# A change to a kernel

A Trainium2 kernel in raw Bass. Each change is traced through the code before it is run; then its result is given, and at the end why.

## The inputs

From the reference program:

~~~python
D_MODEL = 1024
BATCH = 1
SEQ = 256
DEPTH = 1
CHUNK = 64
D_MIX = D_MODEL
N_GROUPS = 4
GROUP_W = D_MIX // N_GROUPS
HEAD_DIM = 64
FOX_HEADS = GROUP_W // HEAD_DIM
FOX_DH = HEAD_DIM
Q_BLOCK = 128
FOX_BIAS_INIT = 2.0
GDN_HEADS = GROUP_W // HEAD_DIM
GDN_DK = HEAD_DIM
GDN_DV = HEAD_DIM
GDN_CONV = 4
HG_HEADS = GROUP_W // HEAD_DIM
HG_DK = HEAD_DIM
HG_DV = HEAD_DIM
HG_KW = HG_HEADS * HG_DK
GLA_HEADS = GROUP_W // HEAD_DIM
GLA_DV = HEAD_DIM
GLA_DK = HEAD_DIM // 2
GLA_KW = GLA_HEADS * GLA_DK
GLA_RANK = 16
GLA_NORM = 16.0
LA_BLOCK = 16
D_FF = ((8 * D_MODEL // 3 + 255) // 256) * 256
FFN_CONV = 3
EPS = 1e-6
IN_SIZES = (
    3 * GROUP_W, FOX_HEADS,
    3 * GROUP_W, GDN_HEADS, GDN_HEADS, GROUP_W,
    HG_KW, HG_KW, GROUP_W, GROUP_W,
    2 * GLA_KW, GROUP_W, GLA_RANK, GROUP_W,
)
IN_COLS = sum(IN_SIZES)
DEPTH_2 = 2
N_A_LAYERS = DEPTH_2 // 2
N_B_LAYERS = DEPTH_2 - N_A_LAYERS
CONV_WIDTH = 3
N_HEADS = 8
HEAD_DIM_2 = D_MODEL // (2 * N_HEADS)
def setup_inputs(seed=0):
    out = dict(first_inputs(seed))
    for name, value in second_inputs(seed + 1).items():
        if name != "x":
            out[name + "_2"] = value
    return out
def setup_inputs(seed=0):
    import zlib
    import numpy as np
    out = dict(_drawn_inputs(seed))
    spreads = {}
    factors = {'fox_b_f': 67.952, 'gla_b_gk': 3.324, 'ffn_conv_b': 2.87, 'g_pre_ple_2': 4.64}
    for name, (base, spread) in spreads.items():
        noise = np.random.default_rng([zlib.crc32(name.encode()), seed]).standard_normal(out[name].shape)
        drawn = base * np.exp(spread * noise) if base else spread * noise
        out[name] = jnp.asarray(drawn.astype(out[name].dtype))
    for name, factor in factors.items():
        out[name] = (out[name] * factor).astype(out[name].dtype)
    return out
~~~

## The kernel

This version passes the check below. Parts that the changes do not touch are left out, as marked.

~~~python
import math
from contextlib import ExitStack
import numpy as np
import concourse.bass as bass
from concourse import mybir
F = mybir.dt.float32
R = mybir.dt.float32r
I32 = mybir.dt.int32
ALU = mybir.AluOpType
ACT = mybir.ActivationFunctionType
AX = mybir.AxisListType.X
P = 128
TOK = 256
TT = TOK // P
D = 1024
KC = D // P
BLK = 2048
RING = 3
EPS = 1e-6
# ... lines 20 to 93 left out
def build(nc, weights, small_in, x_in, masks_in, ident_in, channel_in, row_in, w_gk_in, p_in, table_in,
# ... lines 95 to 98 left out
    with ExitStack() as ctx:
        sems = {}
        def sem(name):
            if name not in sems:
                sems[name] = ctx.enter_context(nc.semaphore(name))
            return sems[name]
# ... lines 105 to 110 left out
        xn = sb("xn", [P, TT, D])
# ... lines 112 to 128 left out
        zeros_r = sb("zeros_r", [P, 512], R)
        arena_offset = -(-nc.sbuf_base // 32) * 32
        arena_store = sb("arena", [P, ARENA])
        arena = {"at": 0, "n": 0}
# ... lines 133 to 209 left out
        PS = ctx.enter_context(nc.psum_tensor("PS", [P, 8, 512], F))
# ... lines 211 to 245 left out
        v_tok = place([P, TT, D])
        bias_t = place([P, N_HEADS, TOK])
        lg1 = [place([P, 2, TOK]) for _ in range(2)]
        lg0 = [place([P, 2, P]) for _ in range(2)]
        at_w = [place([P, 3, P]) for _ in range(2)]
# ... lines 251 to 254 left out
        att_stat = [place([P, 16]) for _ in range(2)]
# ... lines 256 to 295 left out
        def rows_of_chunk(c):
            return slice(c * CHUNK, (c + 1) * CHUNK)
        def gram_bank(b, t, h, c):
            at = (u_of(t, h) % 4) * CHUNK
            return PS[rows_of_chunk(c), b + h % 2, at:at + CHUNK]
        QUARTERS = [slice(HALF * q, HALF * (q + 1)) for q in range(4)]
        def block_at(b, u, rows):
            return PS[rows, b, u * HALF:(u + 1) * HALF]
        def chunk_bank(b, u, c):
            return PS[rows_of_chunk(c), b + c, u * CHUNK:(u + 1) * CHUNK]
        def bank_of_block(n):
            return {3: 7, 4: 6}.get(n, 4 + n % 2)
        def projected(engine, what):
            n = BLOCK_OF[what]
            engine.wait_ge(sem(f"proj_bank_read{n % 2}"), n // 2 + 1)
        ALL_UNITS = [(t, h) for t in range(TT) for h in range(HEADS)]
        def th(v):
            return v.rearrange("p t h -> p (t h)")
        raw_loaded = [sem(f"raw_loaded{s}") for s in range(RING)]
        hi_ready, lo_ready, block_used = sem("hi_ready"), sem("lo_ready"), sem("block_used")
        bank_summed, x_chunk = sem("bank_summed"), sem("x_chunk")
        hi_chunk, lo_chunk = sem("hi_chunk"), sem("lo_chunk")
        def once(event):
            for group, events in ONCE.items():
                if event in events:
                    return sem(group), events.index(event) + 1
        def bank_sum(u, i):
            return sum(SUMS_OF_ROW[:u]) + i
        def y_square(q, i):
            return sum(SQUARES_OF_POST[:q]) + i
        def y_sum(q, i=1):
# ... lines 327 to 333 stand in the diff
            return KC * (p + (p > 5)) + c + 1
        block = ctx.enter_context(nc.Block())
        @block.sync
        def _(sp):
            sp.dma_start(channel[:, 0:KC], channel_in[:, 0:KC]).then_inc(sem("gains_loaded"), 16)
            for b in range(4):
                sp.dma_start(x[:, 2 * b:2 * b + 2, :], x_in[:, 2 * b:2 * b + 2, :]).then_inc(sem(f"x_loaded{b}"), 16)
                quarter = slice(b * BLK // 4, (b + 1) * BLK // 4)
                sp.dma_start(raw[:, 1, quarter], weights[0][:, quarter]) \
                    .then_inc(sem(f"x_loaded{b}") if b < 3 else raw_loaded[1], 16)
                if b == 0:
                    sp.dma_start(raw[:, 0, 0:KC * SMALL], small_in).then_inc(raw_loaded[0], 16)
            for half, done in enumerate((sem("half_loaded"), raw_loaded[2])):
                part = slice(half * BLK // 2, (half + 1) * BLK // 2)
                sp.dma_start(raw[:, 2, part], weights[1][:, part]).then_inc(done, 16)
            sp.dma_start(ident[:, :], ident_in).then_inc(sem("ident_and_channel"), 16)
            sp.dma_start(channel[:, KC:N_PC], channel_in[:, KC:N_PC]).then_inc(sem("ident_and_channel"), 16)
            def weights_in(n):
                sp.wait_ge(lo_ready, n - RING + 1)
                sp.dma_start(raw[:, n % RING, :], weights[n - 1]).then_inc(raw_loaded[n % RING], 16)
            def weights_in_pieces(n):
                sp.wait_ge(lo_ready, n - RING + 1)
                for piece in range(3):
                    rows = slice(32 * piece, 32 * piece + 32)
                    sp.dma_start(raw[rows, n % RING, :], weights[n - 1][rows]).then_inc(sem("piece_loaded"), 16)
                    pieces[0] += 1
                    sp.wait_ge(sem("piece_loaded"), 16 * pieces[0])
                sp.dma_start(raw[96:P, n % RING, :], weights[n - 1][96:P]).then_inc(raw_loaded[n % RING], 16)
            pieces = [0]
            sp.dma_start(w_gk, w_gk_in).then_inc(sem("ident_and_channel"), 16)
            weights_in(3)
# ... lines 365 to 379 left out
                weights_in(n)
            for b in range(4):
                t, half = divmod(b, 2)
                sp.wait_ge(x_chunk, 7 * KC + b + 1)
                sp.dma_start(out[t * P:(t + 1) * P, half * 512:(half + 1) * 512], by_quarter[:, b, :]).then_inc(sem("stored"), 16)
            sp.wait_ge(sem("stored"), 16 * 4)
        @block.gpsimd
        def _(pool):
            own, count = sem("pool_own"), [0]
            def link(ins):
                count[0] += 1
                ins.then_inc(own, 1)
                pool.wait_ge(own, count[0])
            pool.memset(eps[:, :], EPS).then_inc(once("eps_set")[0], 1)
            pool.memset(ones[:, :], 1.0).then_inc(once("ones_set")[0], 1)
            pool.memset(zeros_r[:, :].bitcast(F), 0.0).then_inc(once("zeros")[0], 1)
            pool.wait_ge(sem("mix_done"), 1)
            link(pool.memset(table, NEG))
            pool.dma_start(table[0:BIAS_ROWS - 1, :], table_in).then_inc(sem("table_loaded"), 16)
            pool.dma_start(onehot, onehot_in).then_inc(sem("table_loaded"), 16)
            pool.dma_start(p_tok, p_in[0]).then_inc(sem("p_loaded"), 16)
            pool.wait_ge(*once("bias_rows"))
            pool.dma_start(bias_dram, bias_row).then_inc(sem("bias_stored"), 16)
            pool.wait_ge(sem("bias_stored"), 16)
            every_key = bass.AP(tensor=bias_dram.tensor, offset=0, ap=[[0, P], [1, PER_KEY]])
            pool.dma_start(bias_by_key, every_key).then_inc(sem("bias_stored"), 16)
            pool.wait_ge(sem("bias_stored"), 2 * 16)
            toeplitz = bass.AP(tensor=bias_by_key.tensor, offset=P - 1, ap=[[PER_KEY - 1, P], [N_DIST, N_HEADS], [1, TOK]])
            pool.dma_start(bias_t, toeplitz).then_inc(sem("bias_loaded"), 16)
            pool.wait_ge(sem("p_split"), 1)
# ... lines 410 to 415 stand in the diff
                return pe.matmul(o, lhs, rhs, start=start, stop=stop)
            def block_ready(n):
                pe.wait_ge(hi_ready, n + 1)
                pe.wait_ge(lo_ready, n + 1)
            def columns(n0, slot, bank, operand, channel_major=True, middle=(), chunks=None):
                block_ready(n0)
                a_hi, a_lo = operand
                for f in range(2):
                    if f == 1:
                        for piece in middle:
                            piece()
                    for k in range(KC):
                        if chunks is not None and f == 0:
                            pe.wait_ge(lo_chunk, chunks + k)
                        if channel_major:
                            at = k * 256 + f * P
                            ws_hi, ws_lo = w_hi[:, slot, at:at + P], w_lo[:, slot, at:at + P]
                            o = PS[:, bank, f * TOK:(f + 1) * TOK]
                            mm(o, ws_hi, a_hi[:, k, :], k == 0, False)
                            mm(o, ws_hi, a_lo[:, k, :], False, False)
                            last = mm(o, ws_lo, a_hi[:, k, :], False, k == KC - 1)
                        else:
                            tok = slice(f * P, (f + 1) * P)
                            at = slice(k * 256, (k + 1) * 256)
                            ws_hi, ws_lo = w_hi[:, slot, at], w_lo[:, slot, at]
                            o = PS[:, bank, f * 256:(f + 1) * 256]
                            mm(o, a_hi[:, k, tok], ws_hi, k == 0, False)
                            mm(o, a_hi[:, k, tok], ws_lo, False, False)
                            last = mm(o, a_lo[:, k, tok], ws_hi, False, k == KC - 1)
                last.then_inc(block_used, 1)
# ... lines 446 to 454 left out
            def add(o, lhs, rhs, start=False, stop=False):
                return pe.matmul(o, lhs, rhs, start=start, stop=stop, skip_group_check=True)
# ... lines 457 to 503 left out
                    pe.wait_ge(lo_ready, n0 + 1)
                    part(w_lo, False)
                    middle()
                    part(w_hi, True, last=True).then_inc(block_used, 1)
                else:
                    part(w_hi, True)
                    middle()
                    pe.wait_ge(lo_ready, n0 + 1)
                    part(w_lo, False, last=True).then_inc(block_used, 1)
            def channel_rows(n0, slot, operand, k0, first, final, bank_of=lambda c: c // 2, signal=True, at_chunk=None,
                             order=range(KC), signals=(1, 3, 5)):
                block_ready(n0)
                a_hi, a_lo = operand
                for c in order:
                    if at_chunk:
                        at_chunk(c)
                    o = PS[:, bank_of(c), (c % 2) * TOK:(c % 2 + 1) * TOK]
                    for kk in range(2):
                        at = kk * D + c * P
                        ws_hi, ws_lo = w_hi[:, slot, at:at + P], w_lo[:, slot, at:at + P]
                        add(o, ws_hi, a_hi[:, k0 + kk, :], first and kk == 0 and c % 2 == 0)
                        add(o, ws_hi, a_lo[:, k0 + kk, :])
                        last = add(o, ws_lo, a_hi[:, k0 + kk, :], False, final and kk == 1)
                    if final and signal and c in signals:
                        last.then_inc(bank_summed, 1)
                last.then_inc(block_used, 1)
            def last_rows(n, operand, q, k0=6):
                def seven(c):
                    if c == 7:
                        pe.wait_ge(sem("y_squares"), y_square(q, 1))
                channel_rows(n, n % RING, operand, k0, False, True, at_chunk=seven, order=SIX_FIRST, signals=(6, 1, 3, 5))
# ... lines 535 to 540 stand in the diff
                pe.wait_ge(sem("x_sum"), p + 1)
                last = add(PS[:, bank, 0:TOK], ones[:, :], total[:, 0:TOK], True, True)
                if by_token:
                    for t in range(TT):
                        last = add(PS[:, bank, TOK + 2 * t:TOK + 2 * t + 2], total[:, t * P:(t + 1) * P], ones[:, 0:2], False, True)
                last.then_inc(sem("x_ms"), 1)
            def mean_of_rounded(p, bank):
                pe.wait_ge(sem("x_sum"), p + 1)
                add(PS[:, bank, 0:TOK], ones_r[:, :], sum_hi[:, :], True)
                add(PS[:, bank, 0:TOK], ones_r[:, :], sum_lo[:, :], False, True).then_inc(sem("x_ms"), 1)
            def mean_of_y(q):
                o = PS[:, 7, 0:TOK]
                pe.wait_ge(sem("y_sum"), y_sum(q))
                if q in (1, 4):
                    add(o, ones[:, :], sum_y[:, 0:TOK], True, True).then_inc(sem("y_ms"), 1)
                    return
                add(o, ones[:, :], sum_y[:, 0:TOK], True)
                pe.wait_ge(sem("y_squares"), y_square(q, 5))
                add(o, ones[:, :], sq4[:, 3, TOK:512])
                pe.wait_ge(sem("y_sum"), y_sum(q, 2))
                add(o, ones[:, :], sum_y[:, TOK:512], False, True).then_inc(sem("y_ms"), 1)
# ... lines 562 to 568 stand in the diff
                chunk = lambda c: sq4[:, c // 2, (c % 2) * TOK:(c % 2 + 1) * TOK]
                for c in range(KC):
                    if c < 6:
                        pe.wait_ge(sem("y_squares"), y_square(q, c // 2 + 1))
                    else:
                        pe.wait_ge(sem("last_y_squares"), c - 5)
                    last = add(o, ones[:, :], chunk(c), c == 0, c == KC - 1)
                last.then_inc(sem("y_ms"), 1)
            def last_layer(p, q):
                def token_major(slot, operand, k0, b, bank, first, final, high=True, low=True):
                    t, half = divmod(b, 2)
                    tok = slice(t * P, (t + 1) * P)
                    o = PS[:, bank, :]
                    for kk in range(2):
                        at = slice(kk * D + half * 512, kk * D + (half + 1) * 512)
                        hi, lo = (a[:, k0 + kk, tok] for a in operand)
                        if high:
                            add(o, hi, w_hi[:, slot, at], first and kk == 0)
                            last = add(o, lo, w_hi[:, slot, at])
                        if low:
                            last = add(o, hi, w_lo[:, slot, at], False, final and kk == 1)
                    return last
                n = STEP["ple_proj1"]
                block_ready(n)
                for b in range(4):
                    if b == 1:
                        mean_of_y(q)
                    if b == 3:
                        pe.wait_ge(sem("y_rstd"), q + 1)
                    last = token_major(n % RING, (p_hi, p_lo), 0, b, 4 + b, True, True)
                last.then_inc(block_used, 1)
# ... lines 600 to 990 left out
            keep_busy(13, 4)
# ... lines 992 to 1107 left out
            pe.wait_ge(sem("sc_gc"), 4)
            for j in range(4):
                n = STEP["sc_out"] + j
                pe.wait_ge(sem("sc_hidden"), j + 1)
                if j < 3:
                    channel_rows(n, n % RING, (act_hi, act_lo), 2 * j, j == 0, False)
            last_rows(n, (act_hi, act_lo), 0)
            mean_of_y(0)
            def ffn_and_ple(layer, p, q):
                ffn(1 + layer, p)
                pe.wait_ge(sem("p_split"), layer + 1)
                if layer == 1:
                    last_layer(p, q)
                    return
                def mean_and_last_chunks(c):
                    if c == 2:
                        mean_of_y(q)
                    if c == 6:
                        pe.wait_ge(sem("y_rstd"), q + 1)
                n = STEP[f"ple_proj{layer}"]
                channel_rows(n, n % RING, (p_hi, p_lo), 0, True, True, lambda c: 4 + c // 2, False, mean_and_last_chunks)
                def y_read(c):
                    if c % 2 == 0:
                        pe.wait_ge(sem("y_scaled"), T_PARTS * q + 2 + c // 2)
                for j in range(4):
                    n = STEP[f"ple_gate{layer}"] + j
                    pe.wait_ge(hi_chunk, hi_at(p + 1, 2 * j + 1))
                    pe.wait_ge(lo_chunk, chunk_at(p + 1, 2 * j + 1))
                    channel_rows(n, n % RING, (h_hi, h_lo), 2 * j, j == 0, j == 3, at_chunk=y_read if j == 0 else None)
                    if j == 2:
# ... lines 1138 to 1144 stand in the diff
                if h:
                    pe.wait_ge(sem("logits_read"), h)
                for m in range(2):
                    r = slice(64 * m, 64 * m + 64)
                    mm(PS[:, 6 + m, 0:TOK], q_t[r, h, P:TOK], k_t[r, h, :])
                    last = mm(PS[:, 6 + m, TOK:TOK + P], q_t[r, h, 0:P], k_t[r, h, 0:P])
                last.then_inc(sem("logits"), 1)
            def turn_weights(h):
                if h == 6:
                    pe.wait_ge(sem("logits_read"), 8)
                if 2 <= h < 6:
                    pe.wait_ge(sem("att_copied"), h - 1)
                pe.wait_ge(sem("att_weights"), h + 1)
                bank = h % 2 if h < 6 else h
                for j in range(3):
                    last = pe.transpose(PS[:, bank, j * P:(j + 1) * P], at_w[h % 2][:, (2, 0, 1)[j], :], ident[:, :])
                last.then_inc(sem("att_turned"), 1)
            head_bank = (2, 2, 5, 4)
            mean_bank = (3, 3, 6, 7)
            def heads_out(j):
                pe.wait_ge(sem("v_read"), max(j + 1, (0, 0, 3, 4)[j]))
                pe.wait_ge(sem("att_copied"), 2 * j + 2)
                if j == 1:
                    pe.wait_ge(sem("heads_normed"), 1)
                for hh in range(2):
                    h = 2 * j + hh
                    o = PS[:, head_bank[j], hh * TOK:(hh + 1) * TOK]
                    add(o, v_tok[:, 0, h * P:(h + 1) * P], at_wt[:, h % 4, 0:2, :].rearrange("p j n -> p (j n)"), hh == 0)
                    last = add(o[:, P:TOK], v_tok[:, 1, h * P:(h + 1) * P], at_wt[:, h % 4, 2, :], False, True)
                last.then_inc(sem("heads_out"), 1)
# ... lines 1175 to 1192 left out
            for j, (what, _) in enumerate(ATT_ORDER):
# ... lines 1194 to 1225 left out
        def _(act):
            own, count = sem("act_own"), [0]
            def mark(ins):
                count[0] += 1
                ins.then_inc(own, 1)
            def link(ins):
                mark(ins)
                act.wait_ge(own, count[0])
# ... lines 1234 to 1295 left out
            def rstd_x(p, bank, dst, squared=None):
# ... lines 1297 to 1299 left out
                for part in parts:
                    n = part.shape[1]
                    mark(act.activation(part, PS[:, bank, at:at + n], ACT.Ln, scale=1.0 / D, bias=eps[:, :]))
# ... lines 1303 to 1310 left out
            def squares_of_y(u, q, n_used):
                act.wait_ge(bank_summed, bank_sum(u, 1))
                act.activation(sq4[:, 3, 0:TOK], PS[:, 3, 0:TOK], ACT.Square).then_inc(sem("y_squares"), 1)
                for b in range(3):
                    act.wait_ge(bank_summed, bank_sum(u, b + 2))
                    act.activation(sq4[:, b, :], PS[:, b, :], ACT.Square).then_inc(sem("y_squares"), 1)
                act.wait_ge(block_used, n_used)
                act.activation(sq4[:, 3, TOK:512], PS[:, 3, TOK:512], ACT.Square).then_inc(sem("y_squares"), 1)
# ... lines 1319 to 1323 left out
            def rstd_y(q):
                act.wait_ge(sem("y_ms"), q + 1)
                link(act.activation(r_y, PS[:, 7, 0:TOK], ACT.Ln, scale=1.0 / D, bias=eps[:, :]))
                act.activation(r_y, r_y, ACT.Exp, scale=-0.5).then_inc(sem("y_rstd"), 1)
# ... lines 1328 to 1353 left out
            def gates():
# ... lines 1355 to 1361 left out
                link(act.activation(gate_l, gate_z, ACT.Abs))
                link(act.activation(gate_l, gate_l, ACT.Exp, scale=-1.0))
                act.activation(gate_l, gate_l, ACT.Ln, bias=1.0)
# ... lines 1365 to 1378 left out
            def log_sigmoid(dst, k):
                s = sq[:, (k - 1) * 512:(k - 1) * 512 + dst.shape[1] * dst.shape[2]].rearrange("p (t n) -> p t n", t=TT)
                link(act.activation(s, dst, ACT.Abs))
                link(act.activation(s, s, ACT.Exp, scale=-1.0))
                act.activation(s, s, ACT.Ln, bias=1.0).then_inc(sem("logits_ln"), 1)
# ... lines 1384 to 1399 left out
            def rstd16(ready, done, scale, n=16):
                act.wait_ge(*once(ready))
                s = stat[:, 8:8 + n]
                link(act.activation(s, s, ACT.Ln, scale=scale, bias=eps[:, :]))
# ... lines 1404 to 1433 left out
            def heads_rstd(k):
                act.wait_ge(sem("group_sums"), k + 1)
                s = stat[:, 8:24]
                link(act.activation(s, s, ACT.Ln, scale=1.0 / DH, bias=eps[:, :]))
# ... lines 1438 to 1456 left out
            def fox_exps(r):
                act.wait_ge(sem("fox_max"), 2 * (r + 1))
                for hh in range(2):
                    h = 2 * r + hh
                    act.activation(probs0[:, h, :], PS[:, 6 + hh, 2 * P:3 * P], ACT.Exp, bias=stat[:, 24 + h:25 + h],
                                   accum_out=stat[:, 32 + h:33 + h]).then_inc(sem("fox_probs"), 1)
                    act.activation(probs1[:, h, :], PS[:, 6 + hh, 0:TOK], ACT.Exp, bias=stat[:, 28 + h:29 + h],
# ... lines 1464 to 1572 left out
            def ffn(f, p):
# ... lines 1574 to 1577 left out
                def last_tap(dst, src, q, half, ready):
                    for c in range(2):
# ... lines 1580 to 1582 left out
                        ins = act.activation(dst[:, c, :], src[:, c, :], ACT.Identity, scale=w, bias=b)
# ... lines 1584 to 1691 left out
                act.activation(proj_67, PS[:, 7, :], ACT.Copy).then_inc(sem("proj_copied"), 1)
                ahead(n + 1)
                ahead(n + 2)
                first_operand(5, 2)
                rstd_x(p + 1, 7, r_x[:, 0:TOK])
                act.preload_act_table_set("sigmoid_and_others")
                z = (s_gate, hidden, y_gate, y_up)
                def sigmoid(part):
                    act.wait_ge(sem("ple_z"), part + 1)
                    v = flat(z[part]) if part < 3 else z[3][:, part - 3, :]
                    act.activation(v, v, ACT.Sigmoid).then_inc(sem("gate_sigmoid"), 1)
                sigmoid(0)
                sigmoid(1)
                product_squares(0)
                sigmoid(2)
                product_squares(1)
                sigmoid(3)
                sigmoid(4)
                product_squares(2)
                act.preload_act_table_set(TABLES)
                rstd_y(q + 1)
            def proj_copy(b):
                act.activation(by_quarter[:, b, :], PS[:, 4 + b, :], ACT.Copy).then_inc(sem("proj_copied"), 1)
            def last_products(q):
                z = (s_gate, hidden, y_gate, y_up)
                def gate_sigmoid(b):
                    act.wait_ge(bank_summed, bank_sum(7, b + 1))
                    at = TOK + 2 * (b // 2)
                    act.activation(flat(z[b]), PS[:, b, :], ACT.Sigmoid, scale=r_x[:, at:at + 1]).then_inc(sem("gate_sigmoid"), 1)
                def square(b):
# ... lines 1722 to 1732 stand in the diff
                gate_sigmoid(1)
                square(0)
                square(1)
                gate_sigmoid(2)
# ... lines 1737 to 1745 stand in the diff
            ffn_and_ple(0, 3, 1)
            def query_hi(c):
                act.activation(h_hi[:, c, :], x[:, c, :], ACT.Identity, scale=ch("pre_mix1", c)).then_inc(sem("query_hi"), 1)
            a0 = STEP["att"]
            ahead(a0)
            prepare_led(5, query_hi)
            def soften(h):
                act.wait_ge(sem("logits_read"), h + 1)
                a, l1, l0 = att_stat[h % 2], lg1[h % 2], lg0[h % 2]
                for m in range(2):
                    act.activation(l1[:, m, :], l1[:, m, :], ACT.Exp, scale=-1.0, bias=a[:, m:m + 1], accum_out=a[:, 4 + m:5 + m])
                    ins = act.activation(l0[:, m, :], l0[:, m, :], ACT.Exp, scale=-1.0, bias=a[:, 2 + m:3 + m],
                                         accum_out=a[:, 6 + m:7 + m])
                ins.then_inc(sem("att_exp"), 1)
            def copy_weights(h):
                act.wait_ge(sem("att_turned"), h + 1)
                if h >= 4:
                    act.wait_ge(sem("heads_out"), h // 2 - 1)
                bank = h % 2 if h < 6 else h
                act.activation(flat(at_wt[:, h % 4, :, :]), PS[:, bank, 0:384], ACT.Copy).then_inc(sem("att_copied"), 1)
            def values(j):
                idx = ATT_ORDER.index(("v", j))
                act.wait_ge(block_used, a0 + idx + 1)
                for t in range(TT):
                    ins = act.activation(v_tok[:, t, 256 * j:256 * j + 256], PS[:, ATT_BANK[idx], t * 256:(t + 1) * 256], ACT.Copy,
                                         scale=r_x[:, TOK + 2 * t:TOK + 2 * t + 1])
                ins.then_inc(sem("v_read"), 1)
            def head_squares(j):
                act.wait_ge(sem("heads_out"), j + 1)
                act.activation(head_sq[:, j % 2, 0, :], PS[:, (2, 2, 5, 4)[j], :], ACT.Square)
                act.activation(sq4[:, j, :], PS[:, (2, 2, 5, 4)[j], :], ACT.Square).then_inc(sem("head_squares"), 1)
            def head_rstd(j):
                act.wait_ge(sem("head_ms"), j + 1)
                s = sq4[:, j, :]
                link(act.activation(s, PS[:, (3, 3, 6, 7)[j], :], ACT.Ln, scale=1.0 / P, bias=eps[:, :]))
# ... lines 1781 to 1843 left out
        def _(dve):
            own, count = sem("dve_own"), [0]
            def mark(ins):
                count[0] += 1
                ins.then_inc(own, 1)
            def settle():
                dve.wait_ge(own, count[0])
            def link(ins):
                mark(ins)
                settle()
            def signal(which, n=1):
                settle()
                dve.sem_inc(which, n)
            tt, ts, stt = dve.tensor_tensor, dve.tensor_scalar, dve.scalar_tensor_tensor
# ... lines 1858 to 1864 left out
            def chunk_lo(p, c):
                hi, lo = operand_of(p)
                dve.wait_ge(hi_chunk, hi_at(p, c))
                stt(lo[:, c, :], x[:, c, :], ch(PREP[p], c), hi[:, c, :].bitcast(F), ALU.mult, ALU.subtract) \
                    .then_inc(lo_chunk, 1)
            def sum_of_three(p, dst):
                dve.wait_ge(sem("x_squares"), 4 * p + 2)
                link(tt(dst, sq4[:, 0, :], sq4[:, 1, :], ALU.add))
                dve.wait_ge(sem("x_squares"), 4 * p + 3)
                link(tt(dst, dst, sq4[:, 2, :], ALU.add))
# ... lines 1875 to 1877 left out
            def fold_sum(dst):
                settle()
                tt(dst[:, 0:TOK], dst[:, 0:TOK], dst[:, TOK:512], ALU.add).then_inc(sem("x_sum"), 1)
            def fold_rounded(dst):
                settle()
                near, far = dst[:, 0:TOK], dst[:, TOK:512]
                mark(tt(sum_hi[:, :], near, far, ALU.add))
                link(tt(near, near, far, ALU.add))
# ... lines 1886 to 1917 left out
            def sigmoid_rest(v):
                link(ts(v, v, 1.0, None, ALU.add))
# ... lines 1920 to 1925 left out
            def gates():
                dve.wait_ge(*once("gates_exp"))
                mark(stt(lf, gate_z[:, :, 0:4], 0.0, gate_l[:, :, 0:4], ALU.min, ALU.subtract))
                mark(stt(gd, gate_z[:, :, 4:8], 0.0, gate_l[:, :, 4:8], ALU.max, ALU.add))
                mark(ts(beta, beta, 1.0, None, ALU.add))
                settle()
                mark(ts(nlf, lf, -1.0, None, ALU.mult))
                mark(dve.reciprocal(beta, beta))
                mark(tt(ngd, gd, ea.rearrange("p (o n) -> p o n", o=1).to_broadcast([P, TT, 4]), ALU.mult))
                settle()
                ts(gd, ngd, -1.0, None, ALU.mult).then_inc(once("gates_ready")[0], 1)
            def gate_parts():
# ... lines 1938 to 1940 left out
                settle()
                mark(tt(nlf_lo[:, :, :], nlf, nlf_hi[:, :, :].bitcast(F), ALU.subtract))
                mark(tt(ngd_lo[:, :, :], ngd, ngd_hi[:, :, :].bitcast(F), ALU.subtract))
                settle()
# ... lines 1945 to 1949 left out
            def gk_logs():
# ... lines 1951 to 1953 left out
                link(stt(la[:, :, 2, :], la[:, :, 2, :], 0.0, s, ALU.min, ALU.subtract))
                mark(ts(la[:, :, 2, :], la[:, :, 2, :], 1.0 / 16.0, None, ALU.mult))
# ... lines 1956 to 1962 left out
            def gdn_taps(s, n):
# ... lines 1964 to 1966 left out
                for d in range(1, 4):
                    for f in range(2):
                        dst = chm[:, 2 * s + f, d:TOK]
                        mark(stt(dst, PS[:, bank_of_block(n), f * TOK:(f + 1) * TOK - d], ch("gdn_conv", (3 - d) * 6 + 2 * s + f),
                                 dst, ALU.mult, ALU.add))
                    settle()
# ... lines 1973 to 1978 left out
            def gla_queries_and_keys():
                n = BLOCK_OF["gla_qk"]
                dve.wait_ge(block_used, n + 1)
                stt(chm[:, 8, :], PS[:, 4 + n % 2, 0:TOK], 32.0 ** -0.5, r_1, ALU.mult, ALU.mult)
# ... lines 1983 to 1987 left out
            def gdn_norms():
                dve.wait_ge(*once("gdn_rstd"))
                link(ts(stat[:, 8:16], stat[:, 8:16], DH ** -0.5, None, ALU.mult))
# ... lines 1991 to 1995 left out
                settle()
# ... lines 1997 to 2004 left out
                settle()
            def gdn_grams():
                dve.wait_ge(*once("decay"))
                for t, h in ALL_UNITS:
                    u = u_of(t, h)
                    mark(stt(mt_gd[:, u, :], PS[:, u // 4, (u % 4) * CHUNK:(u % 4 + 1) * CHUNK], beta[:, t, h:h + 1], dec_t[:, u, :],
                             ALU.mult, ALU.mult))
                settle()
            def gdn_a_qk():
                dve.wait_ge(*once("qk_gram"))
                for t, h in ALL_UNITS:
                    u = u_of(t, h)
                    mark(stt(a_qk[:, u, :], PS[:, 6 + u // 4, (u % 4) * CHUNK:(u % 4 + 1) * CHUNK], beta[:, t, h:h + 1], dec_t[:, u, :],
                             ALU.mult, ALU.mult))
                settle()
            def gdn_first_inverse():
                mark(tt(inv_t, mt_gd[:, :, 0:HALF], units(block_mask("pair_t_even"), 8), ALU.mult))
                mark(tt(pair_t_odd, mt_gd[:, :, HALF:CHUNK], units(block_mask("pair_t_odd"), 8), ALU.mult))
                settle()
                tt(c_t, mt_gd, units(packed(1), 8), ALU.mult).then_inc(sem("ct_ready"), 1)
                link(tt(inv_t, units(block_mask("eye"), 8), inv_t, ALU.subtract))
# ... lines 2026 to 2031 left out
            def gdn_xcx(lv):
# ... lines 2033 to 2040 left out
                mark(ts(inv_full[:, :, 0:HALF], inv_t, half_sign("even"), None, ALU.mult))
                dve.wait_ge(sem("xcx"), 5)
                mark(ts(inv_full[:, :, HALF:CHUNK], PS[:, 0, 0:8 * HALF].rearrange("p (u n) -> p u n", n=HALF),
# ... lines 2044 to 2058 left out
            def gdn_state_out(c):
                t, half = divmod(c, 2)
                dve.wait_ge(sem("chunk_done"), c + 1)
                for r in range(2):
                    s = state[:, r, :]
                    ins = stt(s, s, e_last[:, t, half, r:r + 1], PS[:, 2, r * DH:(r + 1) * DH], ALU.mult, ALU.add)
# ... lines 2065 to 2070 left out
            def fox_and_gdn_norm():
# ... lines 2072 to 2074 left out
                link(tt(v, v, s, ALU.mult))
            def fox_gains():
# ... lines 2077 to 2079 left out
                settle()
# ... lines 2081 to 2083 left out
            def la_norm():
# ... lines 2085 to 2089 left out
                settle()
# ... lines 2091 to 2093 left out
            def scale_queries():
                dve.wait_ge(sem("queries_silu"), 1)
                mark(ts(chm[:, 6:8, :], chm[:, 6:8, :], DH ** -0.5, None, ALU.mult))
                settle()
            def gate_gains(first, n):
# ... lines 2099 to 2103 left out
                settle()
            def gdn_out():
                dve.wait_ge(sem("chunk_done"), 4)
                mark(dve.tensor_copy(group_view(1), PS[:, 1, :].rearrange("p (t n) -> p t n", t=TT)))
                settle()
# ... lines 2109 to 2118 left out
            def fox_scale():
                dve.wait_ge(*once("fox_rstd"))
                st = stat[:, 8:24].rearrange("p (t s h) -> p t s h", t=TT, s=2)
                link(ts(st[:, :, 0, :], st[:, :, 0, :], DH ** -0.5, None, ALU.mult))
# ... lines 2123 to 2131 left out
            def fox_out(r):
                dve.wait_ge(sem("fox_probs"), 4 * (r + 1))
                sums = stat[:, 32:40].rearrange("p (t h) -> p t h", t=TT)[:, :, 2 * r:2 * r + 2]
                link(dve.reciprocal(sums, sums))
# ... lines 2136 to 2142 left out
            def la_keys():
# ... lines 2144 to 2146 left out
                mark(stt(la[:, :, 0:2, :].rearrange("p t f n -> p t (f n)"), z, 0.0, s, ALU.min, ALU.subtract))
                link(stt(z, z, 0.0, s, ALU.max, ALU.add))
                ts(z, z, -1.0, None, ALU.mult).then_inc(sem("hg_keys_log"), 1)
# ... lines 2150 to 2311 left out
            def add_post(u, q, y, banks_first=False, between=None):
                scaled, done = sem("y_scaled"), [T_PARTS * q]
                dve.wait_ge(sem("y_rstd"), q + 1)
# ... lines 2315 to 2319 left out
                def update(c):
                    dve.wait_ge(scaled, T_PARTS * q + (c + 1 if c < 2 else c // 2 + 2))
                    stt(x[:, c, :], y_scaled[c // 2][:, c % 2, :], ch("post", KC * q + c), x[:, c, :], ALU.mult, ALU.add) \
# ... lines 2323 to 2371 left out
            def led_chunks(u, q, y, scale, update):
                scaled, hi = sem("y_scaled"), operand_of(u + 1)[0]
                def early(c, gain, prepared):
                    dve.wait_ge(scaled, T_PARTS * q + c + 1)
                    stt(hi[:, c, :], y_scaled[0][:, c, :], gain, prepared, ALU.mult, ALU.add).then_inc(hi_chunk, 1)
# ... lines 2377 to 2382 left out
                def update_half(c):
                    settle()
                    stt(x[:, c, :], y_scaled[c // 2][:, 0, :], ch("post", KC * q + c), x[:, c, :], ALU.mult, ALU.add).then_inc(x_chunk, 1)
# ... lines 2386 to 2409 left out
            def sum_of_y(q):
                done = sem("y_sum")
                if q in (0, 3):
                    dve.wait_ge(sem("y_squares"), y_square(q, 3))
                    link(tt(sum_y, sq4[:, 0, :], sq4[:, 1, :], ALU.add))
                    link(tt(sum_y[:, 0:TOK], sum_y[:, 0:TOK], sum_y[:, TOK:512], ALU.add))
                    tt(sum_y[:, 0:TOK], sum_y[:, 0:TOK], sq4[:, 3, 0:TOK], ALU.add).then_inc(done, 1)
                    dve.wait_ge(sem("y_squares"), y_square(q, 4))
# ... lines 2418 to 2420 left out
                dve.wait_ge(sem("y_squares"), y_square(q, 3))
                link(tt(sum_y, sq4[:, 0, :], sq4[:, 1, :], ALU.add))
                link(tt(total, total, bank_2, ALU.add))
                link(tt(total, total, sq4[:, 3, 0:TOK], ALU.add))
                dve.wait_ge(sem("y_squares"), y_square(q, 4))
                link(tt(bank_2, sq4[:, 2, 0:TOK], sq4[:, 2, TOK:512], ALU.add))
                link(tt(total, total, bank_2, ALU.add))
                dve.wait_ge(sem("y_squares"), y_square(q, 5))
                tt(total, total, sq4[:, 3, TOK:512], ALU.add).then_inc(done, 1)
            add_residual(0, STEP["mix_out"] + 4)
            def older_taps(y, src, col, ready):
                for c in range(2):
                    stt(y[:, c, 1:TOK], src[:, c, 0:TOK - 1], channel[:, bass.ds(col(1) + c, 1)], y[:, c, 1:TOK],
                        ALU.mult, ALU.add).then_inc(ready[0], 1)
                dve.wait_ge(ready[0], ready[1])
                for c in range(2):
                    ins = stt(y[:, c, 2:TOK], src[:, c, 0:TOK - 2], channel[:, bass.ds(col(0) + c, 1)], y[:, c, 2:TOK],
# ... lines 2438 to 2517 left out
            for i in range(4):
# ... lines 2519 to 2539 left out
                for back in (1, 2):
                    for c in range(2):
                        mark(stt(y_gate[:, c, back:TOK], y_up[:, c, 0:TOK - back], ch("sc_conv", (2 - back) * 8 + 2 * i + c),
                                 y_gate[:, c, back:TOK], ALU.mult, ALU.add))
                    settle()
# ... lines 2545 to 2547 left out
                if i == 0:
                    link(tt(z_gate, pair(SC_BANKS[0][2]), units(r_x[:, 0:TOK], 2), ALU.mult))
                else:
                    add_parts(z_gate, SC_BANKS[i][2], n + 3, WIDE + 3 * i)
                    link(tt(z_gate, z_gate, units(r_x[:, 0:TOK], 2), ALU.mult))
# ... lines 2553 to 2592 left out
                    last_products(z, q + 1)
                    return
                def last_square(half):
                    dve.wait_ge(sem("ple_product"), 4 + half)
                    v = prod[:, 6 + half, :]
                    tt(sq4[:, 3, half * TOK:(half + 1) * TOK], v, v, ALU.mult).then_inc(sem("last_y_squares"), 1)
                slot = (n + 5) % RING
                dve.wait_ge(raw_loaded[slot], 16 * ((n + 5) // RING + 1))
                dve.wait_ge(block_used, n + 5 - (RING - 1))
                dve.tensor_copy(w_hi[:, slot, :], raw[:, slot, :]).then_inc(hi_ready, 1)
                read(0)
                read(1)
                product(0)
                read(2)
                product(1)
                read(3, 0)
                read(3, 1)
                product(2)
                product(3, 0)
                product(3, 1)
                last_square(0)
                last_square(1)
                ahead(n + 3)
                add_post(row, q + 1, lambda b: prod[:, 2 * b:2 * b + 2, :])
            def last_products(z, q):
                quarter = lambda v: v.rearrange("p c n -> p (c n)")
                def product(b):
                    dve.wait_ge(sem("gate_sigmoid"), 5 + b + 1)
                    tt(by_quarter[:, b, :], quarter(z[b]), by_quarter[:, b, :], ALU.mult).then_inc(sem("ple_product"), 1)
                def gain(b):
                    dve.wait_ge(sem("ple_product"), 5 + b + 1)
# ... lines 2624 to 2635 stand in the diff
                dve.wait_ge(sem("proj_copied"), 5)
                dve.wait_ge(sem("table_loaded"), 48)
# ... lines 2638 to 2652 stand in the diff
                dve.wait_ge(sem("query_hi"), c + 1)
                stt(h_lo[:, c, :], x[:, c, :], ch("pre_mix1", c), h_hi[:, c, :].bitcast(F), ALU.mult, ALU.subtract) \
                    .then_inc(lo_chunk, 1)
            def lambda_sums():
                lv4 = rows("lambda", 256).rearrange("p (a b d) -> p a b d", a=2, b=2)
                lj = lg1[0].rearrange("p a n -> p (a n)")[:, 0:P].rearrange("p (a d) -> p a d", a=2)
                link(tt(lj, lv4[:, :, 0, :], lv4[:, :, 1, :], ALU.mult))
                dve.tensor_reduce(lam[:, 0:2], lj, AX, ALU.add).then_inc(sem("lambda_sums"), 1)
            def lambda_minus():
                dve.wait_ge(*once("lambda_exps"))
                link(tt(lam[:, 2:3], lam[:, 1:2], lam[:, 0:1], ALU.subtract))
                link(ts(lam[:, 3:4], lam[:, 2:3], -LAMBDA_INIT, None, ALU.add))
            a0 = STEP["att"]
            def keys(j):
                idx = ATT_ORDER.index(("k", j))
                dve.wait_ge(block_used, a0 + idx + 1)
                tt(k_t[:, 2 * j:2 * j + 2, :], pair(ATT_BANK[idx]), units(r_x[:, 0:TOK], 2), ALU.mult).then_inc(sem("kq_read"), 1)
            def queries(j):
                idx = ATT_ORDER.index(("q", j))
                dve.wait_ge(block_used, a0 + idx + 1)
                stt(q_t[:, 2 * j:2 * j + 2, :], pair(ATT_BANK[idx]), DH ** -0.5, units(r_x[:, 0:TOK], 2), ALU.mult, ALU.mult) \
                    .then_inc(sem("kq_read"), 1)
            def head(h):
                a, l1, l0 = att_stat[h % 2], lg1[h % 2], lg0[h % 2]
                dve.wait_ge(sem("logits"), h + 1)
                if h >= 2:
                    dve.wait_ge(sem("att_weights"), h - 1)
                if h == 0:
                    dve.wait_ge(sem("bias_loaded"), 16)
                for m in range(2):
# ... lines 2683 to 2687 left out
            def combine(h):
                a, l1, l0 = att_stat[h % 2], lg1[h % 2], lg0[h % 2]
# ... lines 2690 to 2692 left out
                link(dve.reciprocal(a[:, 8:12], a[:, 4:8]))
                mark(tt(a[:, 9:12:2], a[:, 9:12:2], lam[:, 3:4].to_broadcast([P, 2]), ALU.mult))
                mark(ts(l1[:, 0, :], l1[:, 0, :], a[:, 8:9], None, ALU.mult))
                mark(ts(l0[:, 0, :], l0[:, 0, :], a[:, 10:11], None, ALU.mult))
                settle()
                w1 = at_w[h % 2][:, 0:2, :].rearrange("p a n -> p (a n)")
                stt(w1, l1[:, 1, :], a[:, 9:10], l1[:, 0, :], ALU.mult, ALU.add)
                stt(at_w[h % 2][:, 2, :], l0[:, 1, :], a[:, 11:12], l0[:, 0, :], ALU.mult, ALU.add) \
                    .then_inc(sem("att_weights"), 1)
            def head_norm(j):
                dve.wait_ge(sem("head_rstd"), j + 1)
                stt(q_t[:, 2 * j:2 * j + 2, :], pair((2, 2, 5, 4)[j]), 1.0 - LAMBDA_INIT,
# ... lines 2705 to 2709 left out
            def head_lo(j):
                dve.wait_ge(sem("heads_hi"), j + 1)
                stt(h_lo[:, 2 * j:2 * j + 2, :], q_t[:, 2 * j:2 * j + 2, :], ch("subln"), h_hi[:, 2 * j:2 * j + 2, :].bitcast(F),
# ... lines 2713 to 2774 left out
def row_block_of(w, j):
    return w[256 * j:256 * (j + 1)].reshape(2, P, D).transpose(1, 0, 2).reshape(P, BLK)
# ... lines 2777 to 2781 left out
def weight_stream(a):
# ... lines 2783 to 2796 left out
    for i in range(4):
        for part in (1, 2, 0):
            blocks.append(column_block(w, part * D + 256 * i))
    rows_of(a["w_sc_out_2"][0])
    for layer in range(2):
        if layer == 1:
            for what, j in ATT_ORDER:
                w, at = {"k": (a["w_kv_2"], 0), "q": (a["w_q_2"][0], 0), "v": (a["w_kv_2"], D)}[what]
# ... lines 2805 to 2859 left out
def kernel(**inputs):
# ... lines 2861 to 2876 left out
    result = nc.dram_tensor("result", (TOK, D), F, kind="ExternalOutput").ap()
    build(nc, *args, result)
    r = run_bass_kernel_spmd(nc, [arrays], core_ids=[0])
    return np.ascontiguousarray(r.results[0]["result"]).reshape(1, TOK, D)
~~~

## The check

Each version is built for the chip and then run in the instruction-level simulator with its race detector on. The run must end, and the outputs must be finite and agree with the reference within bounds. A version can fail by a data race, a semaphore race, a deadlock, NaN or inf, wrong values, a read of memory that it has not written, or a refusal by the build. The simulator fills memory that was never written with NaN and refuses most reads of bytes that still belong to an earlier tile.

## Change 1, to the kernel above

~~~diff
--- before.py
+++ after.py
@@ -327,7 +327,7 @@
             return sum(SUMS_OF_POST[:q]) + i
         gain_row = v_tok[:, 0, :]
         by_quarter = prod.rearrange("p c n -> p (c n)").rearrange("p (b n) -> p b n", b=4)
-        sum_of_squares, norm_bias, norm_r = (att_stat[0][:, a:b] for a, b in ((0, 4), (4, 6), (6, 8)))
+        sum_of_squares, norm_bias, norm_r, minus_half = (att_stat[0][:, a:b] for a, b in ((0, 4), (4, 6), (6, 8), (8, 9)))
         def hi_at(p, c):
             return KC * p + c + 1
         def chunk_at(p, c):
@@ -410,6 +410,9 @@
             pool.dma_start(p_tok, p_in[1]).then_inc(sem("p_loaded"), 16)
             pool.wait_ge(sem("heads_out"), 4)
             pool.dma_start(gain_row, last_gain_in.partition_broadcast(P)).then_inc(sem("table_loaded"), 16)
+            link(pool.memset(minus_half, -0.5))
+            pool.wait_ge(sem("y_sum"), y_sum(5, 1))
+            pool.tensor_tensor(norm_r[:, 0:1], norm_bias[:, 0:1], minus_half, ALU.pow).then_inc(sem("first_rate"), 1)
         @block.tensor
         def _(pe):
             def mm(o, lhs, rhs, start=True, stop=True):
@@ -535,6 +538,10 @@
             def keep_busy(n, bank):
                 for _ in range(n):
                     add(PS[:, bank, :], zeros_r[:, 0:P], zeros_r[:, :], True, True)
+            def keep_busy_apart(bank, apart):
+                for n in apart:
+                    for _ in range(4):
+                        add(PS[:, bank, 0:TOK], zeros_r[:, 0:P], zeros_r[:, P + n:P + n + TOK], True, True)
             def mean_of_x(p, bank, total, by_token=False):
                 if p == 0:
                     pe.wait_ge(*once("ones_set"))
@@ -562,7 +569,10 @@
                 if q == 0:
                     pe.wait_ge(sem("table_loaded"), 32)
                     mm(PS[0:N_HEADS, 6, 0:N_DIST], table, onehot).then_inc(once("bias_by_head")[0], 1)
-                keep_busy(5 if q == 0 else 8, 4)
+                if q == 0:
+                    keep_busy(5, 4)
+                else:
+                    keep_busy_apart(4, (0, 8, 4, 12))
             def mean_of_products(q):
                 pe.wait_ge(sem("x_rstd"), 5)
                 o = PS[:, 7, 0:TOK]
@@ -1138,7 +1148,7 @@
                         pe.wait_ge(sem("proj_copied"), layer + 1)
                         mean_of_x(p + 1, 7, sum_x)
                 mean_of_products(q + 1)
-                keep_busy(8, 0)
+                keep_busy_apart(0, (2, 6, 16, 64))
             ffn_and_ple(0, 3, 1)
             def logits(h):
                 pe.wait_ge(sem("kq_read"), (3, 4, 6, 8)[h // 2])
@@ -1722,11 +1732,11 @@
                     act.wait_ge(sem("ple_product"), 5 + b + 1)
                     act.activation(sq4[:, b, :], by_quarter[:, b, :], ACT.Square, accum_out=sum_of_squares[:, b:b + 1]) \
                         .then_inc(sem("y_squares"), 1)
-                def rstd(t):
-                    act.wait_ge(sem("y_squares"), y_square(q, 2 * t + 2))
-                    act.wait_ge(sem("y_sum"), y_sum(q, t + 1))
-                    r = norm_r[:, t:t + 1]
-                    link(act.activation(r, sum_of_squares[:, 2 * t + 1:2 * t + 2], ACT.Ln, scale=1.0 / D, bias=norm_bias[:, t:t + 1]))
+                def rstd():
+                    act.wait_ge(sem("y_squares"), y_square(q, 4))
+                    act.wait_ge(sem("y_sum"), y_sum(q, 2))
+                    r = norm_r[:, 1:2]
+                    link(act.activation(r, sum_of_squares[:, 3:4], ACT.Ln, scale=1.0 / D, bias=norm_bias[:, 1:2]))
                     act.activation(r, r, ACT.Exp, scale=-0.5).then_inc(sem("y_rstd"), 1)
                 act.wait_ge(sem("x_rstd"), 8)
                 gate_sigmoid(0)
@@ -1737,9 +1747,8 @@
                 square(2)
                 gate_sigmoid(3)
                 act.preload_act_table_set(TABLES)
-                rstd(0)
                 square(3)
-                rstd(1)
+                rstd()
             def product_squares(b):
                 act.wait_ge(sem("ple_product"), b + 1)
                 act.activation(sq4[:, b, :], flat(prod[:, 2 * b:2 * b + 2, :]), ACT.Square).then_inc(sem("y_squares"), 1)
@@ -2624,12 +2633,15 @@
                     mark(tt(quarter(z[b]), by_quarter[:, b, :], gain_row[:, (b % 2) * 512:(b % 2 + 1) * 512], ALU.mult))
                 def bias(t):
                     dve.wait_ge(sem("y_squares"), y_square(q, 2 * t + 1))
-                    ts(norm_bias[:, t:t + 1], sum_of_squares[:, 2 * t:2 * t + 1], 1.0 / D, EPS, ALU.mult, ALU.add) \
+                    return ts(norm_bias[:, t:t + 1], sum_of_squares[:, 2 * t:2 * t + 1], 1.0 / D, EPS, ALU.mult, ALU.add)
+                def mean():
+                    dve.wait_ge(sem("y_squares"), y_square(q, 2))
+                    stt(norm_bias[:, 0:1], sum_of_squares[:, 1:2], 1.0 / D, norm_bias[:, 0:1], ALU.mult, ALU.add) \
                         .then_inc(sem("y_sum"), 1)
                 def result(b):
                     if b % 2 == 0:
                         settle()
-                        dve.wait_ge(sem("y_rstd"), q + b // 2 + 1)
+                        dve.wait_ge(*((sem("y_rstd"), q + 1) if b else (sem("first_rate"), 1)))
                         dve.wait_ge(sem("mixed_turned"), 4 + 4)
                     stt(by_quarter[:, b, :], quarter(z[b]), norm_r[:, b // 2:b // 2 + 1], PS[:, 4 + b, :], ALU.mult, ALU.add) \
                         .then_inc(x_chunk, 1)
@@ -2638,15 +2650,18 @@
                 product(0)
                 product(1)
                 gain(0)
-                bias(0)
+                mark(bias(0))
                 gain(1)
+                mean()
                 product(2)
                 gain(2)
-                bias(1)
+                bias(1).then_inc(sem("y_sum"), 1)
+                result(0)
                 product(3)
+                result(1)
                 gain(3)
-                for b in range(4):
-                    result(b)
+                result(2)
+                result(3)
             ffn_and_ple(0, 3, 1)
             fold_sum(sum_x)
             for c in range(KC):
~~~

### Trace

1. The diff in order.
 - `minus_half` is named as `att_stat[0][:, 8:9]`.
 - GpSimd gains a memset of `minus_half`, a wait on `y_sum`, and a `pow` that writes `norm_r[:, 0:1]` and increments the new `first_rate`.
 - `keep_busy_apart` is defined on TensorE. It writes `PS[:, bank, 0:TOK]` from shifted slices of `zeros_r`.
 - One mean helper (lines partly unseen) uses it on bank 4 when `q` is 3.
 - `ffn_and_ple` uses it on bank 0.
 - ScalarE `rstd` handles only half 1, so `y_rstd` gets one increment fewer.
 - VectorE `bias` returns its instruction. The new `mean` updates `norm_bias[:, 0:1]` in place and increments `y_sum`. `result` waits on `first_rate` or `y_rstd`.
 - The VectorE order becomes bias(0), gain(1), mean, product(2), gain(2), bias(1), result(0), product(3), result(1), gain(3), result(2), result(3).

2. `minus_half`: does column 8 still carry attention data when the memset runs? `combine(6)` is the last even head and writes `a[:, 8:12]`. Its `ts(l1[:, 0, :], ..., a[:, 8:9], ...)` is marked and settled before the two `stt`s that lead to `att_weights`. From there the chain is `att_turned`, `att_copied`, `heads_out`. The pool waits `heads_out` 4, which needs `att_copied` 8. Column 8 is free by then. Columns 0:4, 4:6 and 6:8 do not overlap it. `link(pool.memset(...))` waits on `pool_own` before the `pow` reads it. Closed.

3. The `pow`: operands are [P, 1] fp32 in SBUF, with none in PSUM, which the Trainium skill's GPSIMD page forbids to that engine. It reads `norm_bias[:, 0:1]` after `y_sum` reaches `y_sum(5, 1)`. In the final post the increments are `mean` (first) and `bias(1)` (second), both on VectorE in program order. Before the change they were bias(0) and bias(1), so the total stays at 2. The value is sum0/D + EPS + sum1/D raised to -0.5, the intended rate. The Trainium skill does not say whether `pow` is available there, and nothing printed refuses it.

4. `keep_busy_apart`: the moving operand is `zeros_r[:, P + n:P + n + TOK]`. For n = 0 it is 128:384, for 12 it is 140:396, for 64 it is 192:448, all inside 512 columns. The stationary operand is 128 columns and the output 256 fp32, inside one bank. It makes 16 matmuls of 256 columns where there were 8 of 512. Each starts and stops its own group, in the left half of the bank that was written whole before. Any order with a reader that held for the whole bank holds for the half. Closed.

5. ScalarE: `rstd()` waits `y_square(q, 4)`, so square(3)'s accumulator in column 3 has landed, and `y_sum(q, 2)`, so bias(1) has landed. It writes `norm_r[:, 1:2]`, bytes apart from the pool's column 0. The `link` orders Ln before Exp. `y_rstd` moves to q + 1 only, and `result(2)` now waits q + 1. The removed `rstd(0)` takes its waits with it, but `square(3)` has its own `ple_product` wait. No missing count here.

6. Early `result(0)`: can it wait for something behind it on VectorE? It needs `first_rate`, which needs `mean`, which needs square(1) and hence product(1). All precede it. `mixed_turned` 8 comes from left-out lines, and nothing printed ties it to product(3). No cycle is visible.

7. Does `result(0)` or `result(1)` overwrite `by_quarter` while it is read? Square(0) and square(1) are complete, since `mean` waited `y_square(q, 2)`. The gains 0 to 2 that read those quarters are marked, and `result(0)` settles. `result(2)` settles after gain(3), and its `y_rstd` wait follows square(3). The store thresholds on `x_chunk` are met in order b = 0 to 3. Closed.

8. The in-place pair on `norm_bias[:, 0:1]`. The writer is `mark(bias(0))`, the instruction `ts(norm_bias[:, t:t + 1], ...)` with t = 0. The reader is `stt(norm_bias[:, 0:1], sum_of_squares[:, 1:2], 1.0 / D, norm_bias[:, 0:1], ...)`. What orders them? `mark` adds an increment of `dve_own` and no wait. `gain(1)` waits `ple_product` 5 + 1 + 1 = 7, given by product(1), which was issued before bias(0). `mean` waits `y_square(q, 2)`, given by ScalarE's square(1), which itself waits only on products and its own queue. Neither wait descends from bias(0)'s completion.

9. Could a later `settle` or a transitive chain cover it? The first `settle` after bias(0) is in `result(0)`, after `mean` has issued. The `dve_own` increment of bias(0) is therefore not waited for in time. Nothing on another engine waits for bias(0), because its former `y_sum` increment is gone.

10. Is same-queue order enough, with gain(1) between them? The Trainium skill's VectorE page says that the per-op drain does not make a same-engine read-after-write safe. It reports that one intervening DVE op removed the stale read in its measurement, so the value on silicon would likely come out right. That is a timing observation and not a semaphore order, and the same page notes AWS's compiler treats such a pair as needing a semaphore. The printed kernel handles it so: `gdn_taps` runs f = 0 and f = 1, an intervening op, and still settles before the next d. `combine` and the `sc_conv` taps settle likewise. The access pair in `mean`, a read and an overwrite of bytes that bias(0) wrote, is unordered for a detector that goes by semaphores.

11. Weighing: the pool's rate, the counts, the operand ranges and the early results all close. The one open pair is bias(0) against `mean` on `norm_bias[:, 0:1]`, present on every schedule because no wait exists between them. The detector should report it before any wrong value shows. The remaining doubt is whether it accepts queue order with an op between. The forecast is a data race on VectorE.

Verdict before the run: it fails with a data race (chance of passing: 13 in 100).

### Result

The version failed with a data race.

~~~text
RaceCondition: Single-core race (core 0)
READ(arena) without proper synchronization with prior op WRITE(arena) which is DVE instruction #1207, but this READ is only synchronized with DVE instructions through #1205.
Prior Instruction I-10157 : DVE TensorScalarPtr wait:S[y_squares]>=24 out=[dt.float32@arena_set+19993:[[24344, 128], [1, 1]]] in=[dt.float32@arena_set+19989:[[24344, 128], [1, 1]], 0.0009765625, 0.000001] op0=AluOpType.mult reverse0=False op1=AluOpType.add reverse1=False apply_transpose=False is_tensor_scalar_addr=False is_scalar_tensor_tensor=False is_tensor_tensor_scan=False negate_second_output=False  update:S[dve_own]++1
Current Instruction I-10161 : DVE TensorScalarPtr wait:S[y_squares]>=25 out=[dt.float32@arena_set+19993:[[24344, 128], [1, 1]]] in=[dt.float32@arena_set+19990:[[24344, 128], [1, 1]], 0.0009765625, dt.float32@arena_set+19993:[[24344, 128], [1, 1]]] op0=AluOpType.mult reverse0=False op1=AluOpType.add reverse1=False apply_transpose=False is_tensor_scalar_addr=False is_scalar_tensor_tensor=True is_tensor_tensor_scan=False negate_second_output=False  update:S[y_sum]++1
~~~

## Trying a fix

Step 8 found it: I-10157 (`y_squares` 24, DVE #1207) is `bias(0)`, I-10161 (`y_squares` 25) is `mean`, and its read is synchronized only through #1205. `mean` must wait for the marked increment, so `settle()` belongs before its `stt`; the other new readers wait already.

~~~diff
--- before.py
+++ after.py
@@ -2637,4 +2637,5 @@
                 def mean():
                     dve.wait_ge(sem("y_squares"), y_square(q, 2))
+                    settle()
                     stt(norm_bias[:, 0:1], sum_of_squares[:, 1:2], 1.0 / D, norm_bias[:, 0:1], ALU.mult, ALU.add) \
                         .then_inc(sem("y_sum"), 1)
~~~

`settle()` waits for `dve_own` up to the marks of `bias(0)` and `gain(1)`, both issued earlier, so the read and the overwrite in `mean` are ordered and no cycle arises. No count changes. The remaining risk is a fault hidden behind the first: the `pow` on GpSimd, or the early `result(0)` waiting for `mixed_turned`, whose producer is left out. Both look sound from the printed lines. Chance of passing: 86 in 100.

The patched version passed the check.

The run confirms that the missing wait was the fault and that nothing hidden behind it fails the check; the patched version was not run on a chip. `settle()` cures it by waiting on completion. It also waits for the mark of `gain(1)`, whose output `mean` does not read. The rest of the change stays as it was, and the check asks for no other mend.

## Why change 1 failed

The rule, from the message, is that program order on VectorE does not order a write before a later read. Before the change, `bias(0)` incremented `y_sum`, and its reader, `rstd(0)` on ScalarE, waited for that count.

On a chip the harm is unclear: the VectorE page calls such a pair unsafe without a semaphore, yet one intervening DVE op, here `gain(1)`, removed the stale read in its measurement.

The trace in hindsight. Step 8 decided it, and step 9 ruled out a later `settle`; both hold. Step 1 errs in calling the mean helper's lines partly unseen, since `mean_of_y` is printed in full between the listing and the diff. Step 7 counts `gain(2)` among the readers of the quarters that `result(0)` and `result(1)` overwrite, but `gain(2)` reads only quarter 2; the step's conclusion does not depend on it. The patched version keeps the pool's `pow`, the half-bank matmuls and the early `result` calls, which bears out steps 3, 4 and 6 for the check only. Step 6 rested on left-out lines for `mixed_turned`, and step 3 on the absence of a printed refusal of `pow`.

To carry over. When a value is written and then read on one engine, as when its reader moves there from another engine and the writer's cross-engine increment goes with it, look for a wait before the read that covers the writer's completion, directly or through another engine; an increment alone, or another op between, is not one for this race detector.
